# A change to a kernel

A Trainium2 kernel in raw Bass. Each change is traced through the code before it is run; then its result is given, and at the end why.

## The inputs

From the reference program:

~~~python
D_MODEL = 1024
BATCH = 1
SEQ = 512
DEPTH = 1
HEAD_DIM = 64
A_HEADS = 8
A_WIDTH = A_HEADS * HEAD_DIM
DECAY_LORA = 64
ICLR_LORA = 64
GATE_LORA = 160
GN_EPS = 64e-5
B_HEADS = 8
B_WIDTH = B_HEADS * HEAD_DIM
MOBA_BLOCK = 256
MOBA_TOP_K = 3
MOBA_Q_CHUNK = 16
FFN_HIDDEN = ((8 * D_MODEL // 3 + 255) // 256) * 256
RMS_EPS = 1e-6
SHIFT_WIDTH = 3 * A_WIDTH + DECAY_LORA + ICLR_LORA + GATE_LORA
PROJ_WIDTH = SHIFT_WIDTH + 3 * B_WIDTH + 2 * D_MODEL
kernel_name = "hybrid_rwkv7_moba_gated_block"
_drawn_inputs = setup_inputs
def setup_inputs(seed: int = 0) -> dict:
    key = jax.random.key(seed)
    ks = jax.random.split(key, 22)
    L = DEPTH
    f32 = jnp.float32
    def nrm(k, shape, scale):
        return jax.random.normal(k, shape, f32) * scale
    return {
        "x": nrm(ks[0], (BATCH, SEQ, D_MODEL), 1.0),
        "norm_mix_g": 1.0 + nrm(ks[1], (L, D_MODEL), 0.02),
        "w_in": nrm(ks[2], (L, D_MODEL, PROJ_WIDTH), D_MODEL ** -0.5),
        "mu_shift": jax.random.uniform(ks[3], (L, SHIFT_WIDTH), f32),
        "w0": jax.random.uniform(ks[4], (L, A_WIDTH), f32, -6.0, 0.0),
        "w_decay_up": nrm(ks[5], (L, DECAY_LORA, A_WIDTH), 0.5 * DECAY_LORA ** -0.5),
        "a0": nrm(ks[6], (L, A_WIDTH), 0.5),
        "w_iclr_up": nrm(ks[7], (L, ICLR_LORA, A_WIDTH), ICLR_LORA ** -0.5),
        "w_gate_up": nrm(ks[8], (L, GATE_LORA, A_WIDTH), GATE_LORA ** -0.5),
        "k_k": 0.85 + nrm(ks[9], (L, A_WIDTH), 0.05),
        "k_a": 1.0 + nrm(ks[10], (L, A_WIDTH), 0.05),
        "r_k": nrm(ks[11], (L, A_HEADS, HEAD_DIM), 0.1),
        "ln_x_w": 1.0 + nrm(ks[12], (L, A_WIDTH), 0.02),
        "ln_x_b": nrm(ks[13], (L, A_WIDTH), 0.02),
        "w_up_a": nrm(ks[14], (L, A_WIDTH, D_MODEL), A_WIDTH ** -0.5),
        "w_up_b": nrm(ks[15], (L, B_WIDTH, D_MODEL), B_WIDTH ** -0.5),
        "w_o": nrm(ks[16], (L, D_MODEL, D_MODEL), D_MODEL ** -0.5),
        "norm_ffn_g": 1.0 + nrm(ks[17], (L, D_MODEL), 0.02),
        "w_ffn_in": nrm(ks[18], (L, D_MODEL, 2 * FFN_HIDDEN), D_MODEL ** -0.5),
        "w_ffn_out": nrm(ks[19], (L, FFN_HIDDEN, D_MODEL), FFN_HIDDEN ** -0.5),
        "norm_final_g": 1.0 + nrm(ks[20], (D_MODEL,), 0.02),
    }
def setup_inputs(seed=0):
    import zlib
    import numpy as np
    out = dict(_drawn_inputs(seed))
    spreads = {}
    factors = {'norm_mix_g': 3.801,
     'w_decay_up': 7.212,
     'k_k': 27.079,
     'k_a': 3.041,
     'ln_x_w': 61.998,
     'ln_x_b': 59.278,
     'norm_ffn_g': 11.659,
     'norm_final_g': 8.763}
    for name, (base, spread) in spreads.items():
        noise = np.random.default_rng([zlib.crc32(name.encode()), seed]).standard_normal(out[name].shape)
        drawn = base * np.exp(spread * noise) if base else spread * noise
        out[name] = __import__('jax').numpy.asarray(drawn.astype(out[name].dtype))
    for name, factor in factors.items():
        out[name] = (out[name] * factor).astype(out[name].dtype)
    return out
~~~

## The kernel

This version passes the check below. Parts that the changes do not touch are left out, as marked.

~~~python
from contextlib import ExitStack
import concourse.bass as bass
from concourse import mybir
F32 = mybir.dt.float32
F32R = mybir.dt.float32r
U32 = mybir.dt.uint32
ALU = mybir.AluOpType
ACT = mybir.ActivationFunctionType
AX = mybir.AxisListType
P = 128
D = 1024
T = 512
KD = D // P
TT = T // P
HD = 64
AW = 512
NP_ = AW // P
NH = AW // HD
GL = 160
GH = GL // 2
# ... lines 21 to 29 left out
C_Q = 1824
C_KB, C_VB = C_Q + 512, C_Q + 1024
C_GA = C_Q + 1536
# ... lines 33 to 40 stand in the diff
U_FO = 103
N_UNITS = U_FO + FT
N_SHIFT = 15
# ... lines 44 to 46 left out
NSPL = 2
PC = {}
# ... lines 49 to 54 left out
def build(nc, x, norm_mix_g, w_in, mu_shift, w0, w_decay_up, a0, w_iclr_up, w_gate_up, k_k, k_a, r_k,
# ... lines 56 to 58 left out
    w_in, w_up_a, w_up_b, w_o = w_in[0], w_up_a[0], w_up_b[0], w_o[0]
    w_ffn_in, w_ffn_out = w_ffn_in[0], w_ffn_out[0]
    with ExitStack() as ctx:
        at = [(nc.sbuf_base + 31) // 32 * 32]
        top = [0]
        def sb(name, shape, dt=F32):
            t = nc.alloc_sbuf_tensor_at(name, shape, dt, offset=at[0])
            n = 4
            for s in shape[1:]:
                n *= s
            at[0] += (n + 31) // 32 * 32
            top[0] = max(top[0], at[0])
            assert at[0] <= nc.sbuf_usable_end, (name, at[0])
            return t
        def sem(name):
            return ctx.enter_context(nc.semaphore(name))
        PS = ctx.enter_context(nc.psum_tensor("PS", [P, 8, 512], F32))
# ... lines 76 to 81 stand in the diff
        wraw = sb("wraw", [P, NRAW, 1024])
        w_hi = sb("w_hi", [P, NSPL, 1024], F32R)
        w_lo = sb("w_lo", [P, NSPL, 1024], F32R)
        ss = sb("ss", [P, 3, TT])
        rstd = sb("rstd", [P, 3, TT])
        base = at[0]
        yaT_hi = sb("yaT_hi", [P, NP_, T], F32R)
        yaT_lo = sb("yaT_lo", [P, NP_, T], F32R)
        mixers = at[0]
        at[0] = base
        raw = sb("raw", [P, 2, 516])
# ... lines 93 to 98 stand in the diff
        junk = sb("junk", [P, D])
        prow = sb("prow", [P, P])
        tmpi = sb("tmpi", [P, P])
        at[0] = mixers
        rkvT = sb("rkvT", [P, 12, T])
        wupda = sb("wupda", [P, AW])
        wupg = sb("wupg", [GH, 2, AW])
        loraT = sb("loraT", [P, T])
        gdT = sb("gdT", [GH, 2, T])
# ... lines 108 to 150 left out
        at[0] = mixers
        obT_hi = sb("obT_hi", [P, NP_, T], F32R)
# ... lines 153 to 160 stand in the diff
        Pr = sb("Pr", [P, 2, T])
        PT = sb("PT", [P, 2, TT, P])
# ... lines 163 to 166 left out
        obf = sb("obf", [P, T])
        at[0] = mixed
        mixT_hi = sb("mixT_hi", [P, KD, T], F32R)
        mixT_lo = sb("mixT_lo", [P, KD, T], F32R)
        sgate = sb("sgate", [P, 2, 2, T])
        gmul = sb("gmul", [P, 2, 2, T])
        msum = sb("msum", [P, 2, T])
        at[0] = base
        act_hi = sb("act_hi", [P, FT, T], F32R)
        act_lo = sb("act_lo", [P, FT, T], F32R)
        x2 = sb("x2", [P, TT, D])
        sgf = sb("sgf", [P, 2, T])
        gact = sb("gact", [P, 2, T])
        prod = sb("prod", [P, 2, T])
        at[0] = base
        xn2 = sb("xn2", [P, TT, D])
        junk2 = sb("junk2", [P, D])
        at[0] = base
        zT = sb("zT", [P, KD, T])
# ... lines 186 to 192 left out
        w_used = sem("w_used")
# ... lines 194 to 261 left out
        yT_ready = sem("yT_ready")
        ya_ready = sem("ya_ready")
# ... lines 264 to 270 stand in the diff
        sc_ready = sem("sc_ready")
        Pr_ready = sem("Pr_ready")
# ... lines 273 to 308 left out
        def unit_width(u):
            return KD * GH if isinstance(u, int) and u in (U_LORA + 1, U_LORA + 2) else 1024
        def shift_bank(u):
            return 4 + u % 2 if u else 0
        def cols(bank, shape, **k):
            return PS[:, bank, :].rearrange(shape, **k)
        block = ctx.enter_context(nc.Block())
        @block.sync
        def _(sp):
            def start_unit(u, fourth):
                slot = fourth % NRAW
                if not isinstance(u, int) or u >= NRAW:
                    sp.wait_ge(w_lo_ready, u - NRAW + 1)
                return slot
            def load_cols(u, fourth, w, c0, n=P, k0=0):
                slot = start_unit(u, fourth)
                dst = wraw[:, slot, 0:8 * n].rearrange("p (k c) -> p k c", k=8)
                src = w.rearrange("(k p) c -> p k c", p=P)
                for h in range(2):
                    sp.dma_start(dst[:, 4 * h:4 * h + 4, :], src[:, 4 * h:4 * h + 4, bass.ds(c0, n)])\
                      .then_inc(w_loaded[slot], 16)
            def load_rows(u, fourth, w, r0):
                slot = start_unit(u, fourth)
                for h in range(2):
                    sp.dma_start(wraw[:, slot, 512 * h:512 * h + 512],
                                 w[bass.ds(r0, P), 512 * h:512 * h + 512]).then_inc(w_loaded[slot], 16)
            for t in range(TT):
                sp.dma_start(xt[:, t, :], xd[:, t, :]).then_inc(x_loaded[t], 16)
            load_cols(U_LORA, U_LORA, w_in, C_WD)
            for h in range(2):
                load_cols(U_LORA + 1 + h, U_LORA + 1 + h, w_in, C_GD + GH * h, n=GH)
            load_cols(U_RKV, U_RKV, w_in, RKV_TILE[0] * P)
            sp.wait_ge(xT_ready, KD)
            sp.dma_start(wupda[0:HD, :], w_decay_up[0]).then_inc(lora_w_loaded, 16)
            sp.dma_start(wupda[HD:P, :], w_iclr_up[0]).then_inc(lora_w_loaded, 16)
# ... lines 344 to 349 stand in the diff
                for h in range(2):
# ... lines 351 to 362 stand in the diff
                    f = U_GU + 3 * m
                    load_cols(u, f, w_in, C_GA - 4 * P + (4 * i1 + m) * P)
                    load_cols(u + 1, f + 1, w_in, C_GB - 4 * P + (4 * i1 + m) * P)
                    slot = start_unit(u + 2, f + 2)
                    dst = wraw[:, slot, :].rearrange("p (k c) -> p k c", k=8)
                    for h, w in enumerate((w_up_a, w_up_b)):
                        sp.dma_start(dst[:, 4 * h:4 * h + 4, :],
                                     w.rearrange("(k p) c -> p k c", p=P)[:, :, bass.ds((4 * i1 + m - 4) * P, P)])\
                          .then_inc(w_loaded[slot], 16)
            for k in range(KD):
                load_rows(U_WO + k, U_WO + k, w_o, P * k)
            with sp.Fori(0, FT // 2) as i:
                for j in range(2):
                    u = U_FI + 4 * i + 2 * j
                    f = U_FI + 2 * j
                    load_cols(u, f, w_ffn_in, (2 * i + j) * P)
                    load_cols(u + 1, f + 1, w_ffn_in, F + (2 * i + j) * P)
            load_rows(U_FO, U_FO, w_ffn_out, 0)
            with sp.Fori(0, (FT - 2) // 4) as i:
# ... lines 382 to 384 left out
            sp.wait_ge(w_used, N_UNITS)
            sp.dma_start(gfin[:], norm_final_g.partition_broadcast(P)).then_inc(gfin_loaded, 16)
            for t in range(TT):
                sp.wait_ge(fin_ready, t + 1)
                sp.dma_start(outd[:, t, :], fin[:, t % 2, :]).then_inc(out_done[t % 2], 16)
            for i in range(2):
                sp.wait_ge(out_done[i], 16 * TT // 2)
        @block.gpsimd
        def _(pool):
# ... lines 394 to 409 left out
            link(pool.affine_select(out=ident[:], in_=tmpi[:], compare_op=ALU.is_equal, fill=0.0, base=0,
# ... lines 411 to 416 left out
            pool.wait_ge(xT_ready, KD)
# ... lines 418 to 422 left out
            for i in range(2):
                link(pool.affine_select(out=m_si[:, i, :], in_=m_si[:, i, :], compare_op=ALU.is_ge, fill=0.0,
                                        base=i - 1, pattern=[[1, P]], channel_multiplier=-1))
# ... lines 426 to 428 left out
            for li, b in enumerate([1] + LEVELS[:-1]):
# ... lines 430 to 437 left out
                link(pool.affine_select(out=lmask[:, li, :], in_=lmask[:, li, :], compare_op=ALU.not_equal, fill=1.0,
                                        base=0, pattern=[[-1, P]], channel_multiplier=1))
# ... lines 440 to 511 left out
            def after_y3(c):
                pool.wait_ge(yT_ready, c + 1)
# ... lines 514 to 550 left out
        def _(act):
            def split_hi(u, fourth):
                s = fourth % NRAW
                act.wait_ge(w_loaded[s], (u - fourth % NRAW) // NRAW * 32 + 32 if isinstance(u, int)
                            else (u - s) * (32 // NRAW) + 32)
                if not isinstance(u, int) or u >= NSPL:
                    act.wait_ge(w_used, u - NSPL + 1)
                n = unit_width(u)
                act.activation(w_hi[:, fourth % NSPL, 0:n], wraw[:, s, 0:n], ACT.Copy).then_inc(w_hi_ready, 1)
# ... lines 560 to 575 left out
            def h_hi(which, name):
                for k in range(KD):
                    act.wait_ge(xT_ready, which * KD + k + 1)
# ... lines 579 to 583 left out
            def raw_tile(u):
                act.wait_ge(w_used, u + 1)
                if u >= 2:
                    act.wait_ge(mixed_ready, u - 1)
                act.activation(raw[:, u % 2, 1:T + 1], PS[:, shift_bank(u), :], ACT.Copy).then_inc(raw_ready, 1)
            def lora_inputs():
                act.wait_ge(mixed_ready, U_LORA + 3)
                act.activation(loraT[0:HD, :], lmix[0:HD, 0, :], ACT.Tanh)
                act.activation(loraT[HD:P, :], lmix[HD:P, 0, :], ACT.Copy).then_inc(lora_ready, 1)
# ... lines 593 to 606 left out
            def exps(c):
# ... lines 608 to 610 left out
                act.activation(gmid[:], x63[:], ACT.Exp, scale=-CDEC).then_inc(gmid_ready, 1)
# ... lines 612 to 615 left out
                act.activation(Ep[:], X[:], ACT.Exp, scale=-CDEC)
                act.activation(En[:], X[:], ACT.Exp, scale=CDEC)
                act.activation(Ee[:], sg[:], ACT.Exp, scale=-CDEC).then_inc(E_ready, 1)
# ... lines 619 to 621 left out
            def tokens(c):
                for i, (dst, bank) in enumerate(((V_tok, 2), (B_tok, 3), (K_tok, 0))):
# ... lines 624 to 627 left out
                    act.activation(dst[:], PS[:, bank, :], ACT.Copy).then_inc(tok_ready, 1)
            def merge(c, li, half):
                b = LEVELS[li]
                k = 12 * c + 2 * li + half
                hs = slice(4 * half, 4 * half + 4)
                z = cols(6 + half, "p (k h q r) -> p k h q r", k=2, h=4, r=b)
                act.wait_ge(zz_mm, k + 1)
                if li < 5:
                    act.activation(first(Tm[:, hs, :], b), z[:, 0], ACT.Copy)
                    act.activation(second(TmT[:, hs, :], b), z[:, 1], ACT.Copy).then_inc(T_ready, 1)
                else:
                    act.activation(TmT[0:HD, hs, HD:P], PS[0:HD, 6 + half, 0:256].rearrange("p (h d) -> p h d", d=HD),
                                   ACT.Copy).then_inc(T_ready, 1)
            def minus_u(c):
                for half in range(2):
# ... lines 643 to 646 left out
                    act.activation(U_sb[:, 4 * half:4 * half + 4, :],
                                   PS[:, 6 + half, 0:256].rearrange("p (h d) -> p h d", d=HD), ACT.Copy,
                                   scale=-1.0).then_inc(U_ready, 1)
            def gate_out(c):
# ... lines 651 to 653 left out
                act.activation(gsb[:].rearrange("p a b -> p (a b)"), PS[:, 3, :], ACT.Copy).then_inc(gate_ready, 1)
# ... lines 655 to 657 left out
            def y_affine(c):
# ... lines 659 to 661 left out
                for p in range(NP_):
                    ins = act.activation(yT[:, p, :], cols(1, "p (a b) -> p a b", b=P)[:, p, :], ACT.Identity,
                                         bias=pc("ln_b", p, 1), scale=pc("ln_w", p, 1))
# ... lines 665 to 670 stand in the diff
                raw_tile(u)
                if u == 3:
                    lora_inputs()
                if u == 5:
                    sigmoids(0)
                if u == 9:
# ... lines 677 to 684 stand in the diff
                merge(c, 0, 0)
                merge(c, 0, 1)
                if more:
# ... lines 688 to 690 left out
                if more:
# ... lines 692 to 698 left out
                if more:
                    exps(c + 1)
# ... lines 701 to 708 stand in the diff
            split_hi(U_VB + 3, U_VB + 3)
            ya_hi(TT - 1)
            for j in range(2, 4):
                split_hi(U_VB + j + 2, U_VB + j + 2)
            act.wait_ge(yalo_ready, TT)
# ... lines 714 to 727 stand in the diff
                act.wait_ge(sc_ready, k + 1)
                if k >= 2:
                    act.wait_ge(pT_mm, k - 1)
                act.activation(Pr[:, k % 2, 0:n], sc[:, k % 2, 0:n], ACT.Exp, bias=nmax[:, h % 2, t:t + 1],
                               scale=-1.0, accum_out=rsum[:, h % 2, t:t + 1]).then_inc(Pr_ready, 1)
            def probs_T(k):
# ... lines 734 to 737 left out
                act.activation(PT[:, k % 2].rearrange("p a b -> p (a b)")[:, 0:n], PS[:, 4 + k % 2, 0:n], ACT.Copy)\
                   .then_inc(PT_ready, 1)
# ... lines 740 to 746 stand in the diff
                    if k >= 1:
# ... lines 748 to 755 stand in the diff
            with act.Fori(0, 2) as i:
                for m in range(4):
# ... lines 758 to 760 left out
                    for g in range(2):
                        split_hi(u + 2 + g, f + 2 + g)
                        act.wait_ge(w_used, u + g + 1)
                        act.activation(sgate[:, m % 2, g, :], PS[:, b + g, :], ACT.Sigmoid)\
                           .then_inc(sgate_ready, 1)
                    split_hi(u + 4, f + 4)
                    act.wait_ge(msum_ready, 4 * i + m + 1)
                    act.activation(mixT_hi[:, bass.ds(4 * i + m, 1), :], msum[:, m % 2:m % 2 + 1, :], ACT.Copy)\
                       .then_inc(mixhi_ready, 1)
            for k in range(KD):
                split_hi(U_WO + k + 2, U_WO + k + 2)
# ... lines 772 to 775 left out
            with act.Fori(0, FT // 2) as i:
                for j in range(2):
                    u = U_FI + 4 * i + 2 * j
                    f = U_FI + 2 * j
                    split_hi(u + 2, f + 2)
                    act.wait_ge(w_used, u + 1)
                    act.activation(sgf[:, j, :], PS[:, 2 * j, :], ACT.Sigmoid).then_inc(sgf_ready, 1)
                    split_hi(u + 3, f + 3)
                    act.wait_ge(prod_ready, 2 * i + j + 3)
                    act.activation(act_hi[:, bass.ds(2 * i + j, 1), :], prod[:, j:j + 1, :], ACT.Copy)\
                       .then_inc(acthi_ready, 1)
            with act.Fori(0, (FT - 2) // 4) as i:
                for j in range(4):
                    split_hi(U_FO + 2 + 4 * i + j, U_FO + 2 + j)
            act.wait_ge(w_used, N_UNITS)
            for m in range(1, KD, 2):
                act.activation(zT[:, m, :], PS[:, m, :], ACT.Copy).then_inc(zT_ready, 1)
# ... lines 793 to 796 left out
        def _(dve):
# ... lines 798 to 802 left out
            def split_lo(u, fourth):
                s, q = fourth % NRAW, fourth % NSPL
                dve.wait_ge(w_hi_ready, u + 1)
                n = unit_width(u)
                dve.tensor_tensor(w_lo[:, q, 0:n], wraw[:, s, 0:n], w_hi[:, q, 0:n].bitcast(F32), ALU.subtract)\
                   .then_inc(w_lo_ready, 1)
# ... lines 809 to 813 left out
            def norm(src, dst, which, t):
# ... lines 815 to 819 left out
                if dst is not None:
                    dve.tensor_scalar(dst[:, t, :], src[:, t, :], r, None, ALU.mult).then_inc(xn_ready, 1)
            def h_lo(which, name):
                for k in range(KD):
                    dve.wait_ge(hhi_ready, which * KD + k + 1)
# ... lines 825 to 838 left out
            def shift(u):
                np_, j = P, u % 2
                if u == U_LORA:
                    dst, mu = lmix[:, 0, :], pc("mu_wa")
                elif u < U_RKV:
                    np_ = GH
                    dst, mu = lmix[0:GH, u, :], par[0:GH, PC["mu_g"][0] + u - 1:PC["mu_g"][0] + u]
                else:
                    tile = RKV_TILE[u - U_RKV]
                    dst, mu = rkvT[:, tile, :], pc("mu", tile, 1)
# ... lines 849 to 870 left out
            def scores(c):
                for q in range(10):
# ... lines 873 to 875 left out
                    odd = q % 2
                    if q < 2:
                        dst = M_ts[:, 4 * odd:4 * odd + 4, :]
                        mask = m_st[:].unsqueeze(1).to_broadcast([P, 4, P])
                        src = cols(q % 4, "p (h t) -> p h t", h=4)
                    else:
                        h = 4 * odd + 2 * ((q - 2) % 4 // 2)
                        dst = (MT_rb if q < 6 else LK_rk)[:, h:h + 2]
                        mask = m_si[:].unsqueeze(1).to_broadcast([P, 2, 2, P])
                        src = cols(q % 4, "p (h k t) -> p h k t", h=2, k=2)
                    dve.copy_predicated(out=dst, mask=mask.bitcast(U32), data=src).then_inc(score_ready, 1)
# ... lines 887 to 912 left out
            def bonus(c):
# ... lines 914 to 916 left out
                dve.tensor_tensor(bonv[:], cols(2, "p (a b) -> p a b", b=P), rkvT[:, 8:12, c * P:(c + 1) * P],
                                  ALU.mult).then_inc(bonv_ready, 1)
            def state(c):
                src = PS[:, 0, 0:256].rearrange("p (a d) -> p a d", d=HD)
                dve.wait_ge(s_mm, c + 1)
                dve.wait_ge(gg_ready, c + 1)
                if c:
                    link(dve.tensor_tensor(S_tmp[:], src, S_sb[:], ALU.add))
                    dve.wait_ge(y_mm, c + 1)
                    dve.tensor_tensor(S_sb[:], S_tmp[:], wide(gg[:], HD), ALU.mult).then_inc(S_ready, 1)
                else:
                    dve.tensor_tensor(S_sb[:], src, wide(gg[:], HD), ALU.mult).then_inc(S_ready, 1)
# ... lines 929 to 946 left out
            def ya_lo(c):
                cs = slice(c * P, (c + 1) * P)
# ... lines 949 to 952 left out
            for u in range(N_SHIFT):
                split_lo(u + 2, u + 2)
# ... lines 955 to 959 left out
                    key_norm(0)
                if u == 10:
# ... lines 962 to 967 stand in the diff
                merge(c, 0, 1)
                merge(c, 1, 0)
                merge(c, 1, 1)
                if more:
# ... lines 972 to 975 left out
                if more:
# ... lines 977 to 981 left out
                for li in range(4, 6):
                    merge(c, li, 0)
                    merge(c, li, 1)
                state_g(c)
                bonus(c)
                if more:
# ... lines 988 to 1003 stand in the diff
                dve.wait_ge(s_done, k + 1)
                dve.wait_ge(alibi_ready, h + 1)
                if k >= 2:
                    dve.wait_ge(Pr_ready, k - 1)
                dve.tensor_tensor_reduce(sc[:, k % 2, 0:w], PS[:, 2 + k % 2, 0:w], alibi[:, h % 2, T - w:T],
# ... lines 1009 to 1021 left out
                dve.tensor_tensor(obT_lo[:, p, :], obf[:], obT_hi[:, p, :].bitcast(F32), ALU.subtract)\
                   .then_inc(oblo_ready, 1)
# ... lines 1024 to 1030 stand in the diff
                    score_bias(h, t)
                    if t == 1 and h:
# ... lines 1033 to 1040 stand in the diff
            ob_copy(NP_ - 1)
            ob_lo(NP_ - 1)
            dve.memset(ss[:, 0, 0:1], 0.0).then_inc(gmul_ready, 2)
            with dve.Fori(0, 2) as i:
                for m in range(4):
# ... lines 1046 to 1049 left out
                    for g in range(3):
                        split_lo(u + 2 + g, f + 2 + g)
                    dve.wait_ge(sgate_ready, 2 * k + 2)
                    dve.wait_ge(w_used, u + 3)
# ... lines 1054 to 1059 left out
            for k in range(KD):
                split_lo(U_WO + k + 2, U_WO + k + 2)
            dve.memset(ss[:, 0, 0:1], 0.0).then_inc(prod_ready, 2)
            dve.wait_ge(x_again, 16 * TT)
            dve.wait_ge(w_used, U_WO + KD)
# ... lines 1065 to 1072 left out
            with dve.Fori(0, FT // 2) as i:
                for j in range(2):
# ... lines 1075 to 1077 left out
                    split_lo(u + 2, f + 2)
                    dve.wait_ge(sgf_ready, k + 1)
                    dve.tensor_tensor(gact[:, j, :], sgf[:, j, :], PS[:, 2 * j, :], ALU.mult).then_inc(gact_ready, 1)
                    split_lo(u + 3, f + 3)
                    dve.wait_ge(gact_ready, k + 1)
                    dve.wait_ge(w_used, u + 2)
# ... lines 1084 to 1089 left out
            with dve.Fori(0, (FT - 2) // 4) as i:
                for j in range(4):
                    split_lo(U_FO + 2 + 4 * i + j, U_FO + 2 + j)
            dve.wait_ge(w_used, N_UNITS)
            for m in range(0, KD, 2):
# ... lines 1095 to 1109 left out
        def _(pe):
            def three(out_, a_hi, a_lo, b_hi, b_lo, start, stop):
                pe.matmul(out_, a_hi, b_hi, start=start, stop=False)
                pe.matmul(out_, a_hi, b_lo, start=False, stop=False)
                return pe.matmul(out_, a_lo, b_hi, start=False, stop=stop)
            def project(u, fourth, bank, width=P, act_=(hT_hi, hT_lo), k0=0, nk=KD, fresh=None):
                q = fourth % NSPL
                for k in range(nk):
                    if fresh is not None:
                        pe.wait_ge(hlo_ready, fresh + k + 1)
                    w = slice((k0 + k) * width, (k0 + k + 1) * width)
                    ins = three(PS[0:width, bank, :], w_hi[:, q, w], w_lo[:, q, w], act_[0][:, k, :],
                                act_[1][:, k, :], k == 0, k == nk - 1)
                return ins
            def take(u):
                pe.wait_ge(w_lo_ready, u + 1)
# ... lines 1126 to 1156 left out
            def scores(c):
# ... lines 1158 to 1160 left out
                def bank_free(q):
# ... lines 1162 to 1165 left out
                    else:
                        pe.wait_ge(*((nrm2_ready, 1), (hlo_ready, KD), (sg_ready, 1), (a_ready, 1))[q])
                for q in range(0, 10, 2):
                    bank_free(q)
                    bank_free(q + 1)
                    for i in range(4 if q < 2 else 2):
                        for odd in range(2):
                            r = slice(HD * odd, HD * odd + HD)
                            if q < 2:
                                ins = pe.matmul(PS[:, odd, i * P:(i + 1) * P], kkE_R[r, par_, i, 0, :],
                                                Bt[r, i, :], start=True, stop=True)
                            else:
                                p = 2 * ((q - 2) % 4 // 2) + i
                                ins = pe.matmul(PS[:, (q + odd) % 4, i * 2 * P:(i + 1) * 2 * P],
# ... lines 1180 to 1184 left out
            def tokens(c):
                cs = slice(c * P, (c + 1) * P)
                for i, (bank, sd) in enumerate(((2, 7), (3, 8), (0, 9))):
                    pe.wait_ge(score_ready, 10 * c + sd)
                    for p in range(NP_):
                        src = (rkvT[:, 8 + p, cs], Bt[:, p, :], Kt[:, p, :])[i]
                        ins = pe.transpose(PS[:, bank, p * P:(p + 1) * P], src, ident[:])
                    ins.then_inc(tok_mm, 1)
            def products(c, li, half):
                k = 12 * c + 2 * li + half
                if li:
# ... lines 1196 to 1202 left out
                for i in range(4):
                    h = 4 * half + i
                    if li < 5:
# ... lines 1206 to 1211 left out
            def merge(c, li, half):
                b = LEVELS[li]
                k = 12 * c + 2 * li + half
                pe.wait_ge(pr_ready, k + 1)
                if li == 0 and c:
                    pe.wait_ge(U_ready, 2 * (c - 1) + half + 1)
                for i in range(4):
                    h = 4 * half + i
                    w = PR[:, half, i:i + 1, :]
                    if li < 5:
# ... lines 1222 to 1224 left out
                                        second(TmT[:, h:h + 1, :], b)[:, 0], start=True, stop=True)
                    else:
# ... lines 1227 to 1232 stand in the diff
                pe.wait_ge(score_ready, 10 * c + 10)
                if c:
                    pe.wait_ge(S_ready, c)
                pe.wait_ge(pr_ready, 12 * (c + 1))
                for odd in range(2):
                    r = slice(HD * odd, HD * odd + HD)
                    for i in range(4):
                        h = 2 * i + odd
                        o = PS[:, 4 + odd, i * HD:(i + 1) * HD]
                        ins = pe.matmul(o, LK_rk[:, 4 * odd + i, 0, :], V_tok[:, h * HD:(h + 1) * HD], start=True,
# ... lines 1243 to 1251 left out
                for p in range(NP_):
                    for k in range(2):
# ... lines 1254 to 1259 stand in the diff
                    for i in range(4):
                        h = 4 * half + i
# ... lines 1262 to 1264 left out
            def state(c):
                pe.wait_ge(U_ready, 2 * c + 2)
                if c + 1 < TT:
                    pe.wait_ge(nrm2_ready, c + 2)
                for h in range(NH):
                    r = slice(HD * (h % 2), HD * (h % 2) + HD)
                    hc = slice(h * HD, (h + 1) * HD)
                    o = PS[r, 0, (h // 2) * HD:(h // 2 + 1) * HD]
                    pe.matmul(o, K_tok[:, hc], V_tok[:, hc], start=True, stop=False)
                    ins = pe.matmul(o, B_tok[:, hc], U_sb[:, 4 * (h % 2) + h // 2, :], start=False, stop=True)
# ... lines 1275 to 1285 stand in the diff
                        o = PS[:, bank, i * HD:(i + 1) * HD]
                        pe.matmul(o, LK_rk[:, sh, 1, :], V_tok[:, h * HD:(h + 1) * HD], start=True, stop=False)
# ... lines 1288 to 1299 left out
            for u in range(N_SHIFT):
                take(u)
                if u >= 3:
                    pe.wait_ge(raw_ready, u - 1)
                project(u, u, shift_bank(u), GH if u in (U_LORA + 1, U_LORA + 2) else P, fresh=0 if u == 0 else None)\
                    .then_inc(w_used, 1)
# ... lines 1306 to 1312 left out
            for c in range(TT):
                more = c + 1 < TT
                scores(c)
                tokens(c)
                if c:
                    y_T(c - 1)
# ... lines 1319 to 1332 stand in the diff
                    y_T(TT - 1)
                u = U_VB + j
                q = u % NSPL
                take(u)
                for kk_ in range(2):
                    k = 2 * j + kk_
                    w = slice(512 * kk_, 512 * kk_ + 512)
                    for t in range(TT):
                        ts = slice(t * P, (t + 1) * P)
# ... lines 1342 to 1371 stand in the diff
                if k >= 2:
                    pe.wait_ge(PT_ready, k - 1)
# ... lines 1374 to 1385 left out
            def out_T(p):
                pe.wait_ge(O_ready, 2 * p + 2)
                if p:
                    pe.wait_ge(obf_ready, p)
                for t in range(TT):
# ... lines 1391 to 1401 stand in the diff
                if k:
                    values(k - 1)
# ... lines 1404 to 1409 left out
            with pe.Fori(0, 2) as i:
                for m in range(4):
# ... lines 1412 to 1415 left out
                    for g in range(2):
                        take(u + g)
                        if g == 0:
                            pe.wait_ge(gmul_ready, k + 1)
                        project(u + g, f + g, b + g).then_inc(w_used, 1)
                    take(u + 2)
                    project(u + 2, f + 2, b + 2, act_=(yaT_hi, yaT_lo), nk=4)
                    ins = project(u + 2, f + 2, b + 3, act_=(obT_hi, obT_lo), k0=4, nk=4)
                    ins.then_inc(w_used, 1)
            def by_rows(u, fourth, k, start, stop):
                q = fourth % NSPL
                take(u)
                for t in range(TT):
                    ts = slice(t * P, (t + 1) * P)
                    for h in range(2):
                        w = slice(512 * h, 512 * h + 512)
                        ins = three(PS[:, 2 * t + h, :], mixT_hi[:, k, ts], mixT_lo[:, k, ts], w_hi[:, q, w],
                                    w_lo[:, q, w], start, stop)
                ins.then_inc(w_used, 1)
            pe.wait_ge(mixlo_ready, KD)
            for k in range(KD):
                by_rows(U_WO + k, U_WO + k, k, k == 0, k == KD - 1)
            pe.wait_ge(x2_ready, TT)
            transposes(1, xn2)
            with pe.Fori(0, FT // 2) as i:
                for j in range(2):
                    k = 2 * i + j
                    for g in range(2):
                        u = U_FI + 4 * i + 2 * j + g
                        f = U_FI + 2 * j + g
                        take(u)
                        if g == 0:
                            pe.wait_ge(prod_ready, k + 1)
                        project(u, f, 2 * j + g, fresh=KD if j == g == 0 else None).then_inc(w_used, 1)
            def down(u, fourth, k, start, stop):
                q = fourth % NSPL
                take(u)
                for m in range(KD):
                    w = slice(m * P, (m + 1) * P)
# ... lines 1455 to 1457 left out
                ins.then_inc(w_used, 1)
# ... lines 1459 to 1464 left out
            pe.wait_ge(zT_ready, KD)
# ... lines 1466 to 1487 left out
~~~

## The check

Each version is built for the chip and then run in the instruction-level simulator with its race detector on. The run must end, and the outputs must be finite and agree with the reference within bounds. A version can fail by a data race, a semaphore race, a deadlock, NaN or inf, wrong values, a read of memory that it has not written, or a refusal by the build. The simulator fills memory that was never written with NaN and refuses most reads of bytes that still belong to an earlier tile.

## Change 1, to the kernel above

~~~diff
--- before.py
+++ after.py
@@ -33,8 +33,8 @@
 C_GB = C_GA + D
 U_LORA = 0
 U_RKV = 3
-U_VB = 15
-U_QK = 19
+U_QK = 15
+U_VB = 23
 U_GU = 27
 U_WO = 51
 U_FI = 59
@@ -76,6 +76,7 @@
         ident = sb("ident", [P, P])
         blk1 = sb("blk1", [P, P])
         par = sb("par", [P, NPAR])
+        qk_dram = nc.dram_tensor("qk_scratch", (2 * NP_, P, T), F32).ap()
         omka = sb("omka", [P, 4])
         hT_hi = sb("hT_hi", [P, KD, T], F32R)
         hT_lo = sb("hT_lo", [P, KD, T], F32R)
@@ -93,6 +94,8 @@
         rawd = sb("rawd", [P, 2, 512])
         lmix = sb("lmix", [P, 3, 512])
         assert at[0] <= mixers
+        at[0] = base
+        stage = sb("stage", [P, 2, NP_, T])
         at[0] = mixers
         xt = sb("xt", [P, TT, D])
         xn = sb("xn", [P, TT, D])
@@ -153,8 +156,7 @@
         obT_lo = sb("obT_lo", [P, NP_, T], F32R)
         mixed = at[0]
         V_b = sb("V_b", [P, TT, AW])
-        qT = sb("qT", [P, 2, T])
-        kT = sb("kT", [P, 2, T])
+        qkT = sb("qkT", [P, 2 * NP_, T])
         dist = sb("dist", [P, T])
         alibi = sb("alibi", [P, 2, T])
         sc = sb("sc", [P, 2, T])
@@ -264,7 +266,9 @@
         yahi_ready = sem("yahi_ready")
         yalo_ready = sem("yalo_ready")
         vb_ready = sem("vb_ready")
-        qk_ready = sem("qk_ready")
+        fill_ready = sem("fill_ready")
+        qk_stored = [sem(f"qk_stored{i}") for i in range(2)]
+        qk_loaded = [sem(f"qk_loaded{i}") for i in range(NP_)]
         dist_ready = sem("dist_ready")
         alibi_ready = sem("alibi_ready")
         s_done = sem("s_done")
@@ -344,6 +348,15 @@
             sp.dma_start(wupg[:], w_gate_up[0].rearrange("(h p) c -> p h c", p=GH)).then_inc(lora_w_loaded, 16)
             for j in range(1, 12):
                 load_cols(U_RKV + j, U_RKV + j, w_in, RKV_TILE[j] * P)
+            def store_qk(n):
+                sp.wait_ge(fill_ready, n + 1)
+                sp.dma_start(qk_dram[n].rearrange("p (a b) -> p a b", a=NP_), stage[:, n % 2, :, T - P:T])\
+                  .then_inc(qk_stored[n % 2], 16)
+            for n in range(2 * NP_):
+                u = U_QK + n
+                load_cols(u, u, w_in, (C_KB if n % 2 else C_Q) + P * (n // 2))
+                if n >= 4:
+                    store_qk(n - 4)
             for j in range(4):
                 u = U_VB + j
                 slot = start_unit(u, u)
@@ -351,12 +364,15 @@
                     sp.dma_start(wraw[:, slot, 512 * h:512 * h + 512],
                                  w_in[(2 * j + h) * P:(2 * j + h + 1) * P, C_VB:C_VB + AW])\
                       .then_inc(w_loaded[slot], 16)
+                store_qk(4 + j)
             sp.wait_ge(yalo_ready, TT)
+            for i in range(2):
+                sp.wait_ge(qk_stored[i], 16 * NP_)
+            for p in range(NP_):
+                sp.dma_start(qkT[:, 2 * p:2 * p + 2, :], qk_dram[2 * p:2 * p + 2].rearrange("n p t -> p n t"))\
+                  .then_inc(qk_loaded[p], 16)
             for t in range(TT):
                 sp.dma_start(x2[:, t, :], xd[:, t, :]).then_inc(x_again, 16)
-            for p in range(NP_):
-                load_cols(U_QK + 2 * p, U_QK + 2 * p, w_in, C_Q + P * p)
-                load_cols(U_QK + 2 * p + 1, U_QK + 2 * p + 1, w_in, C_KB + P * p)
             with sp.Fori(1, 3) as i1:
                 for m in range(4):
                     u = U_GU - 12 + 12 * i1 + 3 * m
@@ -665,6 +681,9 @@
                 ins.then_inc(yT_ready, 1)
             def ya_hi(c):
                 act.wait_ge(ya_ready, c + 1)
+                if c == TT - 1:
+                    for i in range(2):
+                        act.wait_ge(qk_stored[i], 16 * NP_)
                 act.activation(yaT_hi[:, :, c * P:(c + 1) * P], yT[:], ACT.Copy).then_inc(yahi_ready, 1)
             for u in range(N_SHIFT):
                 split_hi(u + 2, u + 2)
@@ -677,8 +696,17 @@
                     norms(0)
                 if u == 11:
                     exps(0)
+            def fill_out(n):
+                act.wait_ge(w_used, U_QK + n + 1)
+                if n >= 2:
+                    act.wait_ge(qk_stored[n % 2], 16 * (n // 2))
+                act.activation(stage[:, n % 2, :, T - P:T], cols(1, "p (a b) -> p a b", b=P), ACT.Copy,
+                               scale=1.0 if n % 2 else -HD ** -0.5).then_inc(fill_ready, 1)
             for c in range(TT):
                 more = c + 1 < TT
+                if c:
+                    split_hi(U_QK + 2 * c, U_QK + 2 * c)
+                    split_hi(U_QK + 2 * c + 1, U_QK + 2 * c + 1)
                 tokens(c)
                 if c:
                     y_affine(c - 1)
@@ -701,8 +729,13 @@
                 for li in range(4, 6):
                     merge(c, li, 0)
                     merge(c, li, 1)
+                fill_out(2 * c)
                 gate_out(c)
                 minus_u(c)
+                fill_out(2 * c + 1)
+                if not more:
+                    split_hi(U_VB, U_VB)
+                    split_hi(U_VB + 1, U_VB + 1)
                 ystd(c)
             split_hi(U_VB + 2, U_VB + 2)
             y_affine(TT - 1)
@@ -714,14 +747,6 @@
             act.wait_ge(w_used, U_VB + 4)
             for t in range(TT):
                 act.activation(V_b[:, t, :], PS[:, VB_BANK[t], :], ACT.Copy).then_inc(vb_ready, 1)
-            def q_k(p):
-                for i, (dst, scale) in enumerate(((qT, -HD ** -0.5), (kT, 1.0))):
-                    u = U_QK + 2 * p + i
-                    split_hi(u + 2, u + 2)
-                    act.wait_ge(w_used, u + 1)
-                    if p >= 2:
-                        act.wait_ge(s_done, 8 * (p - 1))
-                    act.activation(dst[:, p % 2, :], PS[:, i, :], ACT.Copy, scale=scale).then_inc(qk_ready, 1)
             def probs(h, t):
                 k = TT * h + t
                 n = P * (t + 1)
@@ -740,7 +765,6 @@
             def ob_hi(p):
                 act.wait_ge(obf_ready, p + 1)
                 act.activation(obT_hi[:, p, :], obf[:], ACT.Copy).then_inc(obhi_ready, 1)
-            q_k(0)
             for p in range(NP_):
                 for k in range(8 * p, 8 * p + 8):
                     probs(k // TT, k % TT)
@@ -748,8 +772,6 @@
                         probs_T(k - 1)
                     if k % 8 == 3 and p:
                         ob_hi(p - 1)
-                    if k % 8 == 3 and p + 1 < NP_:
-                        q_k(p + 1)
             probs_T(8 * NP_ - 1)
             ob_hi(NP_ - 1)
             act.wait_ge(oblo_ready, NP_)
@@ -962,6 +984,9 @@
                     key_norm2(0)
             for c in range(TT):
                 more = c + 1 < TT
+                if c:
+                    split_lo(U_QK + 2 * c, U_QK + 2 * c)
+                    split_lo(U_QK + 2 * c + 1, U_QK + 2 * c + 1)
                 scores(c)
                 first_merge(c)
                 merge(c, 0, 0)
@@ -988,16 +1013,15 @@
                     state(c)
                 y_centre(c)
                 y_var(c)
+                if not more:
+                    split_lo(U_VB, U_VB)
+                    split_lo(U_VB + 1, U_VB + 1)
                 y_rstd(c)
             split_lo(U_VB + 2, U_VB + 2)
             split_lo(U_VB + 3, U_VB + 3)
             ya_lo(TT - 1)
             for j in range(2, 4):
                 split_lo(U_VB + j + 2, U_VB + j + 2)
-            def q_k_split(p):
-                for i in range(2):
-                    u = U_QK + 2 * p + i
-                    split_lo(u + 2, u + 2)
             def score_bias(h, t):
                 k = TT * h + t
                 w = P * (t + 1)
@@ -1024,7 +1048,6 @@
             def ob_copy(p):
                 dve.wait_ge(oT_mm, p + 1)
                 dve.tensor_copy(obf[:], PS[:, 7, :]).then_inc(obf_ready, 1)
-            q_k_split(0)
             for h in range(NH):
                 p = h // 2
                 for t in range(TT):
@@ -1033,8 +1056,6 @@
                         attn_out(h - 1)
                     if t == 3 and h % 2 == 0 and p:
                         ob_copy(p - 1)
-                if h % 2 == 0 and p + 1 < NP_:
-                    q_k_split(p + 1)
                 if h % 2 == 1 and p:
                     ob_lo(p - 1)
             attn_out(NH - 1)
@@ -1227,6 +1248,19 @@
                         ins = pe.matmul(PS[0:HD, 6 + half, i * HD:(i + 1) * HD], PR[HD:P, half, i, 0:HD],
                                         TmT[HD:P, h, HD:P], start=True, stop=True)
                 ins.then_inc(zz_mm, 1)
+            def fill(c, i, k0, nk):
+                u = U_QK + 2 * c + i
+                q = u % NSPL
+                for k in range(k0, k0 + nk):
+                    if k == 0:
+                        take(u)
+                        if c or i:
+                            pe.wait_ge(*((fill_ready, 2 * c + 1) if i else (yT_ready, c)))
+                    w = slice(k * P, (k + 1) * P)
+                    ins = three(PS[:, 1, :], w_hi[:, q, w], w_lo[:, q, w], hT_hi[:, k, :], hT_lo[:, k, :], k == 0,
+                                k == KD - 1)
+                if k == KD - 1:
+                    ins.then_inc(w_used, 1)
             def solve(c):
                 par_ = c % 2
                 pe.wait_ge(tok_ready, 3 * c + 3)
@@ -1254,6 +1288,7 @@
                         ins = pe.matmul(PS[:, 3, p * P:(p + 1) * P], wupg[:, k, p * P:(p + 1) * P],
                                         gdT[:, k, c * P:(c + 1) * P], start=k == 0, stop=k == 1)
                 ins.then_inc(gate_mm, 1)
+                fill(c, 1, 0, 2)
                 for half in range(2):
                     pe.wait_ge(G_ready, 2 * c + half + 1)
                     pe.wait_ge(T_ready, 12 * (c + 1))
@@ -1275,11 +1310,11 @@
                 ins.then_inc(s_mm, 1)
             def outputs(c):
                 par_ = c % 2
-                if c:
-                    pe.wait_ge(yT_ready, c)
                 pe.wait_ge(U_ready, 2 * c + 2)
                 pe.wait_ge(G_ready, 2 * c + 1)
-                for odd, bank in ((0, 1), (1, 4)):
+                for odd, bank in ((1, 4), (0, 1)):
+                    if bank == 1:
+                        pe.wait_ge(fill_ready, 2 * c + 2)
                     r = slice(HD * odd, HD * odd + HD)
                     for i in range(4):
                         h, sh = 2 * i + odd, 4 * odd + i
@@ -1319,14 +1354,19 @@
                 for li in range(6):
                     products(c, li, 0)
                     products(c, li, 1)
+                    fill(c, 0, li, 1)
                     merge(c, li, 0)
                     merge(c, li, 1)
                     if more and li == 0:
                         lora(c + 1)
                     if more and li == 1:
                         key_norm(c + 1)
+                fill(c, 0, 6, 2)
                 solve(c)
-                state(c) if more else None
+                fill(c, 1, 2, 3)
+                if more:
+                    state(c)
+                fill(c, 1, 5, 3)
                 outputs(c)
             for j in range(4):
                 if j == 1:
@@ -1342,30 +1382,19 @@
                         ins = three(PS[:, VB_BANK[t], :], hT_hi[:, k, ts], hT_lo[:, k, ts], w_hi[:, q, w], w_lo[:, q, w],
                                     k == 0, k == KD - 1)
                 ins.then_inc(w_used, 1)
-            def q_k(p):
-                for i in range(2):
-                    u = U_QK + 2 * p + i
-                    take(u)
-                    if p:
-                        pe.wait_ge(qk_ready, 2 * (p - 1) + i + 1)
-                    elif i:
-                        pe.wait_ge(yT_ready, TT)
-                    else:
-                        pe.wait_ge(vb_ready, 1)
-                    project(u, u, i).then_inc(w_used, 1)
             def attn_scores(k):
                 h, t = k // TT, k % TT
                 r = slice(HD * (h % 2), HD * (h % 2) + HD)
-                if t == 0:
-                    pe.wait_ge(qk_ready, 2 * (h // 2) + 2)
+                if t == 0 and h % 2 == 0:
+                    pe.wait_ge(qk_loaded[h // 2], 16)
                 if k >= 2:
                     pe.wait_ge(sc_ready, k - 1)
                 else:
                     pe.wait_ge(vb_ready, TT)
                     pe.wait_ge(bonv_ready, TT)
                     pe.wait_ge(gate_ready, TT)
-                pe.matmul(PS[:, 2 + k % 2, 0:P * (t + 1)], qT[r, (h // 2) % 2, t * P:(t + 1) * P],
-                          kT[r, (h // 2) % 2, 0:P * (t + 1)], start=True, stop=True).then_inc(s_done, 1)
+                pe.matmul(PS[:, 2 + k % 2, 0:P * (t + 1)], qkT[r, h - h % 2, t * P:(t + 1) * P],
+                          qkT[r, h - h % 2 + 1, 0:P * (t + 1)], start=True, stop=True).then_inc(s_done, 1)
             def probs_T(k):
                 t = k % TT
                 pe.wait_ge(Pr_ready, k + 1)
@@ -1391,11 +1420,8 @@
                     ins = pe.transpose(PS[:, 7, t * P:(t + 1) * P], O_sb[:, t, :], ident[:])
                 ins.then_inc(oT_mm, 1)
             NK = TT * NH
-            q_k(0)
             attn_scores(0)
             for k in range(NK):
-                if k % 8 == 3 and k // 8 + 1 < NP_:
-                    q_k(k // 8 + 1)
                 if k + 1 < NK:
                     attn_scores(k + 1)
                 probs_T(k)
~~~

### Trace

1. Inventory, in diff order.
- Units are renumbered: U_QK=15..22, U_VB=23..26, and U_GU stays 27.
- New DRAM tensor `qk_dram` [8,128,512]. New `stage` [P,2,4,512] at `base`. `qT`/`kT` become `qkT` [P,8,512].
- Semaphores `fill_ready`, `qk_stored[2]` and `qk_loaded[4]` replace `qk_ready`.
- SP: q/k loads move before V, with `store_qk` interleaved, and four reloads follow `yalo_ready`.
- ACT: `ya_hi(3)` waits for the stores, `fill_out` is added, splits move into the chunk loop, and `q_k` is removed.
- DVE: matching split moves.
- PE: `fill` accumulates in bank 1 in pieces, `outputs` swaps its bank order, `q_k` is removed, and attention reads `qkT`.

2. Stage bytes. `stage` is 2*4*512*4 = 16384 B, which is exactly yaT_hi (8192) plus yaT_lo (8192). The slice `stage[:, n % 2, :, T - P:T]` is therefore the chunk-3 columns of yaT_hi (n even) or yaT_lo (n odd). `ya_hi(0..2)` and the matching low parts write columns 0..383, which are disjoint. `ya_hi(3)` waits for both `qk_stored` at 64, and each parity gets four stores of 16. The low part subtracts yaT_hi, so it has to follow `ya_hi(3)`; its wait lines are left out.

3. Does `stage` hit `raw` (0..4128), `rawd` (to 8224) or `lmix` (to 14368)? It does. `fill_out(0)` waits for w_used 16, which PE gives after the chunk-0 merges. Those depend on DVE's scores, issued after all 15 shifts. ACT's own printed lmix reads in `lora_inputs` raise `lora_ready`, which PE waits for in `lora(0)` before it gives w_used 16. The old readers are finished.

4. Unit order. The shift loop splits units 2..16. Chunks 1, 2 and 3 split 17/18, 19/20 and 21/22. The end of chunk 3 splits 23/24, followed by 25, 26, 27 and 28. ACT and DVE agree, and the gate loop continues at 29. PE takes 15/16 in chunk 0, up to 21/22 in chunk 3, then 23..26. Every unit appears once and in order, so `w_used`, `w_hi_ready` and `w_lo_ready` still equal unit counts.

5. Deadlock at a chunk start? `split_hi(18)` needs w_used 17, given by `fill(0,1,5,3)`. PE reaches it after `state(0)`, which needs U_ready 2 (ACT `minus_u(0)`, earlier) and nrm2_ready 2 (DVE, before its own `state`). `fill(0,1,0,2)` needs fill_ready 1, from `fill_out(0)`, which ACT issues before `gate_out`. `outputs(0)` needs fill_ready 2, and `fill_out(1)` needs only w_used 17. DVE's `state(0)` waits for y_mm, but ACT does not need that before `fill_out(1)`. No cycle forms.

6. SP loop. NRAW is not printed; the four-unit loops and `32 // NRAW` suggest 4. Load 19 needs w_lo 16, load 20 needs 17, load 21 needs 18 (chunk 1), load 22 needs 19, load 23 needs 20 (chunk 2), load 24 needs 21, load 25 needs 22 (chunk 3) and load 26 needs 23. Stores 0..7 follow these loads and need fill_ready 1..8.
- Middle trip: `fill_out(4)` needs qk_stored[0] at 32, that is stores 0 and 2. Store 2 follows load 21, whose w_lo 18 came at the start of chunk 1.
- Last trips: `fill_out(6)` needs store 4, behind load 23 (w_lo 20, chunk 2). `fill_out(7)` needs store 5, behind load 24 (w_lo 21, chunk 2). Both are satisfiable.
- Chunk 3 splits 21/22, whose loads precede stores 2 and 3. Load 23 precedes store 4, and load 24 precedes store 5, so the late splits have data.

7. Two stores on one semaphore: can partial counts mix? Store n+2 is issued after fill_ready n+3, and `fill_out(n+2)` waited for the full count of store n. Only one store per parity is in flight, so the full-count rule that the Trainium skill's DMA page gives is respected.

8. Bank 1. Who else touches it while a fill is open? The chunk-0 `bank_free` tuple assigns bank 0 to nrm2, bank 2 to sg and bank 3 to a, so lora and key_norm stay out of bank 1. Tokens use 2, 3 and 0; gate 3; bonus 2; state 0; merges 6 and 7. The products lines are left out. The fill opens with start only at k=0, so no second group clears its bits. For c≥1, `(yT_ready, c)` orders it behind the `y_affine` read.

9. For c=0, `fill(0,0,0,1)` has only `take(15)`. Is DVE's q=9 read of bank 1 finished? DVE runs `scores` before `first_merge`, and PE's level-0 products precede the fill and should consume that result. The product wait is left out, so this rests on a data dependence that the passing kernel needs anyway.

10. `fill(c,1)` waits for fill_ready 2c+1, the read of q. `outputs` writes bank 4 first under G_ready 2c+1, and solve had already waited for it. Bank 1 waits for fill_ready 2c+2. The removed `yT_ready, c` is covered by the earlier wait in `fill(c,0,...)`. Matmuls complete in program order, so a final y_mm increment still covers both banks.

11. Among the removed `q_k` waits were vb_ready 1, yT_ready TT, qk_ready and s_done. `attn_scores(0)` still waits for vb_ready TT, and ACT gives that after `y_affine(3)`. All pairs now stay resident in `qkT`, so the s_done reuse guard is unnecessary.

12. Values. `-HD ** -0.5` is applied for even n, whose columns are `C_Q + P * (n // 2)`; odd n is k with scale 1. The PSUM column a*128+b goes to stage[a,b] and to DRAM column a*128+b. The reload puts pair p in planes 2p and 2p+1. Indices `h - h % 2` and `h - h % 2 + 1` pick them: h=0 gives 0/1, h=5 gives 4/5, h=7 gives 6/7. SP waits for both stored counts before any reload, and each load has its own semaphore.

13. Where does `qkT` land? From base: mixed at 32768, V_b to 40960, qkT to 57344, dist to 59392, alibi to 63488, sc to 67584, Pr to 71680, PT to 75776, then small tiles and obf. x2 starts at 2*22*2048 = 90112, which leaves about 14 KiB. The reload is gated by yalo_ready 4, behind the chunk work. The pool wait before writing `dist`, now shifted by 8192 B, is left out.

14. Later overlays. sgate at 65536 covers sc, Pr and part of PT. ACT writes it after w_used 28, behind all attention matmuls. mixT covers V_b, qkT, dist and part of alibi; its first write comes after msum, which needs the gate projections.

15. Around `yalo_ready`: SP holds load 27 until ya_lo(3). DVE issues `ya_lo(TT - 1)` before its split 27, and ACT issues `ya_hi(TT - 1)` before its own. `ya_hi(3)` needs store 7, behind load 26 (w_lo 23, from chunk 3) and fill_ready 8. That closes.

16. Weighing: no fault follows from the printed lines. The riskiest new access is `stage` lying over the chunk-3 columns of yaT, closed by `act.wait_ge(qk_stored[i], 16 * NP_)`. Next is the first bank-1 fill of chunk 0, which leans on an unseen product wait. The forecast is that the version should pass.

Verdict before the run: it passes the check (chance of passing: 83 in 100).

### Result

The version passed the check.

## Why change 1 passed

A near version failed with a data race:

~~~text
RaceCondition: Single-core race (core 0)
WRITE(yaT_lo_61) without proper synchronization with prior op READ(stage_65) that updates qk_stored1 to 64, but this WRITE only waited on qk_stored1 >= 48. The prior op is SDMA packets on HWDGE queue of SP (qSPDynamicHW) engines 0,1,2,3,4,5,6,7,8,9,10,11,12,13,14,15 (#68 on engine 0).
Prior Instruction I-251 :  SP DMACopy wait:S[fill_ready]>=8 out=[dt.float32@qk_scratch_set+458752:[[128, 512], [1, 1], [1, 128]]] in=[dt.float32@stage_65_set+2432:[[4096, 128], [512, 4], [1, 128]]] queue=qSPDynamicHW mode=Copy oob_is_err=True cce_op=AluOpType.bypass single_packet=False ant_dge_precooked=False  update:S[qk_stored1]+=16
[cut]
~~~

From that version to this one:

~~~diff
--- before.py
+++ after.py
@@ -682,4 +682,7 @@
             def ya_hi(c):
                 act.wait_ge(ya_ready, c + 1)
+                if c == TT - 1:
+                    for i in range(2):
+                        act.wait_ge(qk_stored[i], 16 * NP_)
                 act.activation(yaT_hi[:, :, c * P:(c + 1) * P], yT[:], ACT.Copy).then_inc(yahi_ready, 1)
             for u in range(N_SHIFT):
~~~

`stage` takes 16384 bytes at `base`, exactly the bytes of `yaT_hi` and `yaT_lo`. Its slices `T - P:T` are their chunk-3 columns: even fills lie in `yaT_hi`, odd fills in `yaT_lo`. SP's last store may still be reading its slice when chunk 3 writes its result. `fill_ready` says only that a slice is filled. `fill_out(7)` waits for `qk_stored[1]` at 16 * 3 = 48, which covers stores 1, 3 and 5 but not 7.

The near version lacks only the `if c == TT - 1` waits, and its message shows this. The reader is the SP copy that waits for `fill_ready` >= 8. It writes `qk_scratch` at 458752 = 7 * 128 * 512 from `stage` at 2432 = 2048 + 384, so it is store 7. The write to `yaT_lo` had waited only for 48 of 64.

With `act.wait_ge(qk_stored[i], 16 * NP_)`, `ya_hi(3)` waits for both counts at 64. The DVE write then likely inherits this through `yahi_ready`; that wait is left out. The deciding rule is in the Trainium skill's DMA page: only the full semaphore count shows that a DMA is done. The message applies it.

On a chip. No chip run of this version is shown, and a pass in the simulator leaves that open.

The trace in hindsight. The forecast was right. Step 2 decided it, and step 16 named the same access and line.

Step 5 is false in "DVE's state(0) waits for y_mm": that wait stands under `if c:`, and `state(0)` waits only for `s_mm` and `gg_ready` at 1.

Step 14 is false in "part of alibi": `mixT` covers 32768 to 65536, so all of `alibi` (59392 to 63488) and the first 2048 bytes of `sc`. It is also false in "covers sc": `sgate` starts at 65536 and overlaps only the last 2048 bytes of `sc`.

Left-out lines carried the `yahi_ready` link (step 2), the product wait (steps 8 and 9) and the `dist` gate (step 13). NRAW as 4 was inferred (step 6). The pass settles these in the simulator only.

To carry over. When a DMA staging buffer is laid over a result buffer, check that the first write of the result onto a slot's bytes is ordered after the last store from that slot, as by a wait for its full count, not just for the count that the last refill needed.
